# A change to a kernel

A Trainium2 kernel in raw Bass. Each change is traced through the code before it is run; then its result is given, and at the end why.

## The inputs

From the reference program:

~~~python
D_MODEL = 1024
BATCH = 1
SEQ = 512
DEPTH = 1
N_Q_HEADS = 16
N_KV_HEADS = 2
HEAD_DIM = 64
Q_GROUP = N_Q_HEADS // N_KV_HEADS
WINDOW = 128
BLOCK = 128
ATTN_W = N_Q_HEADS * HEAD_DIM
KV_W = N_KV_HEADS * HEAD_DIM
N_BUCKETS = 32
MAX_DISTANCE = 128
LRU_W = D_MODEL
LRU_BLOCKS = 8
LRU_BW = LRU_W // LRU_BLOCKS
CONV_W = 4
LRU_C = 8.0
N_EXPERTS = 16
N_GROUPS = 4
EXPERTS_PER_GROUP = N_EXPERTS // N_GROUPS
TOP_K = 2
EXPERT_FF = 512
ALPHA = (2 * DEPTH) ** 0.25
BETA = (8 * DEPTH) ** -0.25
LN_EPS = 1e-5
IN_SPLITS = (ATTN_W, KV_W, KV_W, LRU_W, LRU_W, D_MODEL, D_MODEL)
IN_W = sum(IN_SPLITS)
kernel_name = "hybrid_swa_rglru_grouped_moe_deepnorm_adaln"
~~~

The reference program's inputs, by name, type and shape:

~~~text
x: float32 [1, 512, 1024]
c: float32 [1, 1024]
ada_w: float32 [1, 1024, 6144]
ada_b: float32 [1, 6144]
w_in: float32 [1, 1024, 5376]
attn_sink: float32 [1, 16]
rel_bias: float32 [32, 16]
conv_w: float32 [1, 4, 1024]
conv_b: float32 [1, 1024]
lru_wa: float32 [1, 8, 128, 128]
lru_ba: float32 [1, 1024]
lru_wx: float32 [1, 8, 128, 128]
lru_bx: float32 [1, 1024]
lru_lambda: float32 [1, 1024]
w_out: float32 [1, 1024, 1024]
ln1_g: float32 [1, 1024]
ln1_b: float32 [1, 1024]
router_w: float32 [1024, 16]
router_b: float32 [16]
moe_w_gate: float32 [1, 16, 1024, 512]
moe_w_up: float32 [1, 16, 1024, 512]
moe_w_down: float32 [1, 16, 512, 1024]
ln2_g: float32 [1, 1024]
ln2_b: float32 [1, 1024]
~~~

## The kernel

This version passes the check below. Parts that the changes do not touch are left out, as marked.

~~~python
import math
from contextlib import ExitStack
import numpy as np
import concourse.bass as bass
from concourse import mybir
ALU = mybir.AluOpType
ACT = mybir.ActivationFunctionType
AX = mybir.AxisListType
F32 = mybir.dt.float32
F32R = mybir.dt.float32r
BF16 = mybir.dt.bfloat16
I32 = mybir.dt.int32
U32 = mybir.dt.uint32
P = 128
D = 1024
KT = D // P
T = 512
NT = T // P
NQ, HD = 16, 64
WIN = 128
NBUCKET, MAXDIST = 32, 128
NE, GRP, EPG = 16, 4, 4
FF = 512
FT = FF // P
ALPHA = 2 ** 0.25
EPS = 1e-5
LRU_C = 8.0
MASKED = -1e30
COL_Q, COL_K, COL_V, COL_LX = 0, 1024, 1152, 1280
COL_LG, COL_GA, COL_GB = 2304, 3328, 4352
TILES = ([("k", 0, COL_K), ("v", 0, COL_V)]
         + [("lx", i, COL_LX + P * i) for i in range(KT)]
         + [("q", i, COL_Q + P * i) for i in range(KT)]
         + [("lg", i, COL_LG + P * i) for i in range(KT)]
         + [("gb", i, COL_GB + P * i) for i in range(KT)]
         + [("ga", i, COL_GA + P * i) for i in range(KT)])
NPROJ = len(TILES)
AT = {(kind, i): s for s, (kind, i, _) in enumerate(TILES)}
NSLOT = NPROJ + 1
SPLITS = ([[s + 2] for s in range(39)] + [[41, 42], [43, 44], [45, 46], [47, 48], [49]])
OUT_ORDER = [(t, k) for t in range(2) for k in range(KT)] + [(2, 0), (3, 0), (2, 1), (3, 1)] + [(t, k) for t in (2, 3) for k in range(2, KT)]
NU = 16
START = [13 + (3 * n) // 2 for n in range(NU)]
UNIT_AT = {s: n for n, s in enumerate(START)}
NA2 = 16
A2_BUFS = 3
A2_AT = [3 + (10 * n) // NA2 for n in range(NA2)]
SUB = 32
NOVER = 31
NBLK = NE + NOVER
TCOL = NBLK + 5
NSLOTS = 3
C_ID, C_LOW, C_HOT, C_TOK, C_EXP, C_LT, C_GT, C_COLG, C_SEL, C_END = 0, 128, 256, 640, 644, 660, 676, 692, 693, 709
C_IOTA, C_ROW, C_FLIP = C_END, C_END + 64, C_END + 64 + P
FIRST, MORE, LAST, NUM = 0, NE, 2 * NE, 3 * NE
def constants():
    c = np.zeros((P, C_END + 64 + 2 * P), np.float32)
    c[:, C_ID:C_ID + P] = np.eye(P)
    c[:, C_LOW:C_LOW + P] = np.triu(np.ones((P, P)), 1)
    dist = np.arange(383) - 127
    exact = NBUCKET // 2
    d = np.maximum(dist, 0)
    df = np.maximum(d, 1).astype(np.float32)
    large = exact + (np.log(df / exact) / math.log(MAXDIST / exact) * (NBUCKET - exact)).astype(np.int32)
    bucket = np.where(d < exact, d, np.minimum(large, NBUCKET - 1))
    for j in range(383):
        if 0 <= dist[j] < WIN:
            c[bucket[j], C_HOT + j] = 1.0
        else:
            c[NBUCKET, C_HOT + j] = MASKED
    c[NBUCKET, C_HOT + 383] = MASKED
    c[:, C_TOK:C_TOK + NT] = np.arange(P)[:, None] + P * np.arange(NT)[None]
    c[:, C_EXP:C_EXP + NE] = np.arange(NE)
    i, j = np.arange(4)[:, None], np.arange(4)[None]
    c[:, C_LT:C_LT + 16] = np.where(i < j, 0.0, np.where(i > j, np.finfo(np.float32).tiny, 3e38)).ravel()
    c[:, C_SEL:C_SEL + NE] = np.arange(P)[:, None] % 32 == np.arange(NE)[None]
    c[:, C_COLG] = np.arange(P) // SUB
    c[:, C_IOTA:C_IOTA + 64] = np.arange(64)
    c[:, C_FLIP:C_FLIP + P] = np.eye(P)[::-1]
    c[:, C_ROW:C_ROW + P] = np.arange(P) % SUB
    return c
def hybrid_layer(nc, x, c, ada_w, ada_b, w_in, attn_sink, rel_bias, conv_w, conv_b, lru_wa, lru_ba,
                 lru_wx, lru_bx, lru_lambda, w_out, ln1_g, ln1_b, router_w, router_b, moe_w_gate,
                 moe_w_up, moe_w_down, ln2_g, ln2_b, consts, out):
    def dram(name, shape, dt=F32):
        return nc.dram_tensor(name, shape, dt, kind="Internal").ap()
# ... lines 87 to 91 left out
    with ctx:
        base = 16512
        top = [base]
        def region(nbytes):
            at = top[0]
            top[0] += nbytes
            assert top[0] <= 229344, top[0]
            return at
        def at(offset, name, shape, dt=F32):
            size = 4 * int(np.prod(shape[1:]))
            assert offset + size <= 229344, name
            return nc.alloc_sbuf_tensor_at(name, shape, dt, offset=offset), offset + size
        KB = 1024
        R_S = region(5 * KB + 768)
        R_A = region(16 * KB)
        R_B = region(16 * KB)
        R_W = region(36 * KB)
        R_Q = region(16 * KB)
        R_U = region(32 * KB)
        R_Y = region(16 * KB)
        R_Z = region(32 * KB)
        R_T = region(38 * KB)
        def small(name, shape, dt=F32):
            t, end = at(small.at, name, shape, dt)
            small.at = (end + 31) // 32 * 32
            assert small.at <= R_A
            return t
        small.at = R_S
        cst = small("cst", [P, C_END])
        ident = cst[:, C_ID:C_ID + P]
        ones = small("ones", [P, P])
        pcol = small("pcol", [P, 64])
        k8 = small("k8", [P, KT])
# ... lines 125 to 215 left out
        def route(name, shape, dt=F32):
            t, route.at = at(route.at, name, shape, dt)
            route.at = (route.at + 31) // 32 * 32
            return t
        route.at = R_A
        rw = small("rw_sb", [P, KT, 32])
        rbr = small("rbr_sb", [1, NE])
        lg_ = route("lg_", [P, NT, NE])
        sc = route("sc", [P, NT, NE])
        cge = route("cge", [P, 256])
        cgt = route("cgt", [P, 256])
        rank = route("rank", [P, NT * GRP, EPG])
        sel = route("sel", [P, NT * GRP, EPG])
        gsc = route("gsc", [P, NT, GRP])
        grank = route("grank", [P, NT, GRP])
        mm = route("mm", [P, NT, NE], BF16)
        low_b = route("low_b", [P, P], BF16)
        ones_b = route("ones_b", [P, P], BF16)
        r2 = route("r2", [P, 2, NT, NE])
        t128 = route("t128", [P, 2, NT, NE])
        cntq = route("cntq", [P, NE])
        ovc = route("ovc", [P, NE])
        ovi = route("ovi", [P, NE])
        ovs = route("ovs", [P, NE])
        ctrlf = route("ctrlf", [P, NUM + 1])
        wr = route("wr", [P, 2, NT])
        wsum = route("wsum", [P, NT])
        pr = route("pr", [P, 2, NT])
        fr = route("fr", [P, 2, NT])
        wb = route("wb", [P, 2, NT])
        yrf = route("yrf", [P, 2, NT])
        red = route("red", [P, 2, NT])
        prq = route("prq", [P, 2, NT])
        iota = route("iota", [P, 64 + P])
        at_pos = route("at_pos", [P, 2, NT, P], F32R)
        at_blk = route("at_blk", [P, 2, NT, TCOL], F32R)
        at_w = route("at_w", [P, 2, NT, TCOL])
        wtok = route("wtok", [P, 2, NT])
        assert route.at <= R_A + 16 * KB, route.at - R_A
        wgu, wdn = [], []
        for i, homes in enumerate(((R_Q, R_U + 16 * KB, R_Y), (R_Z, R_Z + 16 * KB, R_T), (R_B, R_W, R_W + 16 * KB))):
            wgu.append([at(homes[m], f"w{'gu'[m]}{i}", [P, KT, FF])[0] for m in range(2)])
            wdn.append(at(homes[2], f"wd{i}", [P, FT, D])[0])
        assert R_Z + 32 * KB == R_T and R_B + 16 * KB == R_W
        wg_first = wgu[0][0]
        wgu[0][0] = at(R_A, "wg0_later", [P, KT, FF])[0]
        o = R_T + 16 * KB
        xring = []
        for i in range(2):
            t_, o = at(o, f"xring{i}", [P, 256])
            xring.append(t_)
        xs, o = at(o, "xs", [P, KT, SUB])
        hsil, o = at(o, "hsil", [P, 256])
        h_sb, o = at(o, "h_sb", [P, FF // 4])
        hT, o = at(o, "hT", [P, FT, SUB])
        ysb = [at(R_W + 32 * KB + KB * i, f"ysb{i}", [P, 256])[0] for i in range(4)]
        gate2c, o = at(o, "gate2c", [P, 256])
        wcol, o = at(o, "wcol", [P, 64])
        g1r, o = at(o, "g1r", [P, D])
        b1r, o = at(o, "b1r", [P, D])
        idx, o = at(o, "idx", [P, TCOL], U32)
        o = (o + 31) // 32 * 32
        ctrl, o = at(o, "ctrl", [P, NUM + 1], I32)
        assert o <= R_T + 38 * KB
        g2r, _ = at(R_Q, "g2r", [P, D])
        be2r, _ = at(R_Q + 4 * KB, "be2r", [P, D])
        fsum = small("fsum", [P, NT, 3])
        fin = [[at(home + 4 * KB * i, f"fin{i}{j}", [P, D])[0] for j, home in enumerate((R_A, R_U + 16 * KB, R_Y))]
               for i in range(NT)]
        psum = ctx.enter_context(nc.psum_tensor("psum", [P, 8, 512], F32))
        bank = [psum[:, i, :] for i in range(8)]
        scores = psum[:, 2:4, :].rearrange("p a (b s) -> p a b s", b=2)
        ptps = psum[:, 4:6, :].rearrange("p a (b h q) -> p a b h q", b=2, h=2)
        XB = (1, 2, 3, 5)
        def sem(name):
            return ctx.enter_context(nc.semaphore(name))
        id_in, const_in, param_in, adab_in, small_in = (sem(n) for n in ("id_in", "const_in", "param_in", "adab_in", "small_in"))
        x_in = [sem(f"x_in{c}") for c in range(2)]
        ada1_sem = [sem(f"ada1_in{j}") for j in range(8)]
        ada2_sem = [sem(f"ada2_in{j}") for j in range(A2_BUFS)]
        raw_in = [sem(f"raw_in{i}") for i in range(3)]
        gu_in = [[sem(f"gu_in{i}_{half}") for half in range(2)] for i in range(NSLOTS)]
        dn_in = [sem(f"dn_in{i}") for i in range(NSLOTS)]
        gath = [sem(f"gath{i}") for i in range(2)]
# ... lines 300 to 309 left out
        names = """setup_done pcol_ps bvec_ps xT_ps u_even u_odd mod1_ps mod1_sb u_hi u_lo split_hi split_lo proj_ps evac
            pcol_sb exp_small dve_order c_done bvec_sb conv_done lr_ps li_ps er_done ti_done
            ix_done ta_done m2_done sqrt_done h_done sc_ps mod1_row logit_done exp_done pt_ps pt_sb o_ps pn_done
            ya_done sq_done g_arg g_tanh gelu_done yb_done y_done y_hi y_lo ada2_used
            mod2_raw mod2_row wout_ps wo_used ln_sqrt_in ln_sqrt x1_done u2_done u2T_ps u2T_sb part_ps part_sb logits_ps
            rt_exp_in rt_exp m_done pos_ps ctrl_done pool_went pe_went y_zero z_done idx_ready onehots idx_ps slotw wcol_ps
            fin_z fin_s fin_sqrt xs_rdy gu_ps silu_done h_done_m
            hT_sb d_ps y_ev fin_n fin_out v_ps v_sb idn_done pool_in t_done a2_done route_done exp_table x1_sum x1_mean""".split()
        S = {n: sem(n) for n in names}
# ... lines 319 to 325 left out
        y_v = y_d.rearrange("r (g n) -> g r n", g=4)
        def load_gate_up(sp, e, slot, half):
            ks = slice(4 * half, 4 * half + 4)
            for m, v in enumerate((wg_v, wu_v)):
                sp.dma_start(wgu[slot][m][:, ks, :], v[e][:, ks, :]).then_inc(gu_in[slot][half], 16)
        def load_down(sp, e, slot):
            for half in range(2):
                sp.dma_start(wdn[slot][:, 2 * half:2 * half + 2, :], wd_v[e][:, half, :, :]).then_inc(dn_in[slot], 16)
        @block.sync
        def _(sp):
# ... lines 336 to 338 left out
            def load_x(q):
                sp.dma_start(x_sb[:, :, 512 * q:512 * q + 512], x_v[:, :, 512 * q:512 * q + 512]).then_inc(x_in[q], 16)
            def load_tile(t):
                if t >= 3:
                    sp.wait_ge(S["split_lo"], t - 2)
                if t < NPROJ:
                    col = TILES[t][2]
                    sp.dma_start(raw[t % 3][:, :].rearrange("p (k n) -> p k n", k=KT),
                                 w_in_v[:, :, col:col + P]).then_inc(raw_in[t % 3], 16)
                else:
                    k = t - NPROJ
                    sp.dma_start(raw[t % 3][:, :], w_out[0, k * P:(k + 1) * P, :]).then_inc(raw_in[t % 3], 16)
# ... lines 351 to 358 left out
            def load_bias(hg):
                if hg >= 2:
                    sp.wait_ge(S["logit_done"], 4 * (hg - 1))
                for par in range(2):
                    src = bass.AP(bias_vec_d.tensor, (4 * hg + par) * 384, [[1, P], [2 * 384, 2], [1, 256]])
                    sp.dma_start(bias[hg % 2][:, par, :, :], src).then_inc(bias_in[hg % 2], 16)
# ... lines 365 to 385 left out
            def row_of(i):
                return mod_flat[i * D:(i + 1) * D].partition_broadcast(P)
            sp.wait_ge(S["proj_ps"], NPROJ - 2)
            sp.dma_start(gate1r[:, :], row_of(0)).then_inc(rows_in, 16)
# ... lines 390 to 396 left out
            for half in range(2):
                ks = slice(4 * half, 4 * half + 4)
                sp.dma_start(wg_first[:, ks, :], wg_v[0][:, ks, :]).then_inc(gu_in[0][half], 16)
                sp.dma_start(wgu[0][1][:, ks, :], wu_v[0][:, ks, :]).then_inc(gu_in[0][half], 16)
            load_down(sp, 0, 0)
            def piece(e, slot, m, half):
                ks = slice(4 * half, 4 * half + 4)
                sp.dma_start(wgu[slot][m][:, ks, :], (wg_v, wu_v)[m][e][:, ks, :]).then_inc(gu_in[slot][half], 16)
            for m in range(2):
                for half in range(2):
                    sp.wait_ge(S["wo_used"], 2 * m + half + 1)
                    piece(1, 1, m, half)
            for half in range(2):
                sp.wait_ge(S["wo_used"], 5 + half)
                sp.dma_start(wdn[1][:, 2 * half:2 * half + 2, :], wd_v[1][:, half, :, :]).then_inc(dn_in[1], 16)
            sp.wait_ge(S["wo_used"], KT)
            sp.dma_start(iota[:, :], consts[:, C_IOTA:C_IOTA + 64 + P]).then_inc(iota_in, 16)
            for g in range(4):
                sp.dma_start(gate2c[32 * g:32 * g + 32, :],
                             mod_flat[2 * D + 256 * g:2 * D + 256 * g + 256].partition_broadcast(32)).then_inc(ln1_in, 16)
            for half in range(2):
                piece(2, 2, 0, half)
            sp.wait_ge(S["part_ps"], 3)
            sp.wait_ge(S["fin_n"], NT)
            for t in range(2):
                sp.wait_ge(u2_st[t], 16)
            for half in range(2):
                piece(2, 2, 1, half)
            sp.wait_ge(S["u2_done"], NT)
            sp.wait_ge(u2_st[2], 16)
            load_down(sp, 2, 2)
            sp.wait_ge(S["logits_ps"], NT)
            sp.dma_start(g1r[:, :], ln1_g[0].partition_broadcast(P)).then_inc(ln1_in, 16)
            sp.dma_start(b1r[:, :], ln1_b[0].partition_broadcast(P)).then_inc(ln1_in, 16)
            sp.wait_ge(S["ctrl_done"], 1)
            sp.wait_ge(S["wcol_ps"], 1)
            sp.wait_ge(S["route_done"], 1)
            for half in range(2):
                piece(3, 0, 0, half)
            def last_block(i):
                return sp.value_load(ctrl[0:1, i], min_val=0, max_val=NBLK - 1)
            def refill(e, slot, last):
                sp.wait_ge(S["gu_ps"], last + 1)
                for half in range(2):
                    if slot > 0:
                        piece(e, slot, 0, half)
                    piece(e, slot, 1, half)
                sp.wait_ge(S["d_ps"], last + 1)
                load_down(sp, e, slot)
            with sp.Fori(1, 5) as trip:
                for slot in range(NSLOTS):
                    refill(3 * trip + slot, slot, last_block(bass.ds(3 * trip + (LAST + slot - 3), 1)))
                last = last_block(bass.ds(3 * trip + LAST, 1))
                sp.wait_ge(S["gu_ps"], last + 1)
                for half in range(2):
                    piece(3 * trip + 3, 0, 0, half)
            refill(15, 0, last_block(slice(LAST + 12, LAST + 13)))
            sp.dma_start(g2r[:, :], ln2_g[0].partition_broadcast(P)).then_inc(rows_in, 16)
            sp.dma_start(be2r[:, :], ln2_b[0].partition_broadcast(P)).then_inc(rows_in, 16)
            for t in range(NT):
                sp.wait_ge(S["fin_out"], t + 1)
                sp.dma_start(out[0, t * P:(t + 1) * P, :], fin[t][0][:, :]).then_inc(out_st, 16)
            sp.wait_ge(out_st, 16 * NT)
        @block.gpsimd
        def _(pool):
            pool.dma_start(rbs[0:NBUCKET, :], rel_bias).then_inc(S["pool_in"], 16)
            pool.dma_start(sinkt[:, :], attn_sink[0].partition_broadcast(P)).then_inc(S["pool_in"], 16)
            pool.wait_ge(S["u_lo"], 1)
            pool.dma_start(flip[:, :], consts[:, C_FLIP:C_FLIP + P]).then_inc(flip_in, 16)
            pool.wait_ge(S["proj_ps"], 1)
            for n in range(NA2):
                j, half = n // 2, n % 2
                if n == A2_BUFS:
                    for h in range(2):
                        for g in range(4):
                            lo_ = 2 * D + (4 * h + g) * 512
                            gg = (g + 2 * h) % 4
                            pool.dma_start(adab2[32 * gg:32 * gg + 32, h, :],
# ... lines 475 to 496 left out
            def gather(par):
                pool.indirect_dma_start(xring[par][:, :], None, u2_g,
                                        bass.IndirectOffsetOnAxis(ap=idn[par][:, 0:1], axis=0)).then_inc(gath[par], 16)
            for par in range(2):
                pool.tensor_copy(idn[par][:, :], idx[:, par:par + 1]).then_inc(S["idn_done"], 1)
                pool.wait_ge(S["idn_done"], par + 1)
                gather(par)
            pool.wait_ge(S["ctrl_done"], 1)
            nblk = pool.value_load(ctrl[0:1, NUM:NUM + 1], min_val=NE, max_val=NBLK)
            with pool.Fori(0, nblk, 4) as b:
                for j in range(4):
                    pool.wait_ge(S["xs_rdy"], b + (j + 1))
                    pool.sem_inc(S["pool_went"], 1)
                    pool.tensor_copy(idn[j % 2][:, :], idx[:, bass.ds(b + (j + 2), 1)]).then_inc(S["idn_done"], 1)
                    pool.wait_ge(S["idn_done"], b + (j + 3))
                    pool.sem_inc(S["pool_went"], 1)
# ... lines 513 to 527 left out
        def _(act):
            A = act.activation
            act.dma_start(ccol[:, :], c[0].rearrange("(p j) -> p j", j=8)).then_inc(small_in, 16)
            act.dma_start(cst[:, C_ID:C_ID + P], consts[:, C_ID:C_ID + P]).then_inc(id_in, 16)
            act.wait_ge(S["setup_done"], 6)
            for g in range(4):
                act.dma_start(adab1[32 * g:32 * g + 1, :], ada_b[0, g * 512:(g + 1) * 512].rearrange("(a n) -> a n", a=1))\
                    .then_inc(adab_in, 16)
            for j, (a, b) in enumerate(((conv_w[0].rearrange("j (k p) -> (j k) p", p=P), 32),
# ... lines 537 to 541 left out
                act.dma_start(prm[r:r + b, :], a).then_inc(param_in, 16)
            act.dma_start(cst[:, P:C_END], consts[:, P:C_END]).then_inc(const_in, 16)
            act.wait_ge(small_in, 16)
            A(tiny[:, 0, :], ccol[:, :], ACT.Exp, scale=-1.0).then_inc(S["exp_small"], 1)
            act.wait_ge(S["pcol_ps"], 1)
            A(pcol[:, :], bank[7][:, 0:64], ACT.Copy).then_inc(S["pcol_sb"], 1)
            act.wait_ge(S["dve_order"], 4)
            A(tiny[:, 1, :], tiny[:, 1, :], ACT.Exp).then_inc(S["exp_small"], 1)
            act.wait_ge(S["bvec_ps"], 1)
# ... lines 551 to 580 left out
            def evacuate(s):
# ... lines 582 to 599 left out
                elif kind == "gb":
                    act.wait_ge(S["gelu_done"], min(KT, KT - 1 + i))
                    if i >= 2:
                        act.wait_ge(S["yb_done"], i - 1)
                    A(gt[i % 2][:, :], b, ACT.Tanh, scale=0.5).then_inc(S["evac"], 1)
                else:
                    act.wait_ge(S["yb_done"], min(KT, KT - 1 + i))
                    if i >= 2:
                        act.wait_ge(S["y_done"], i - 1)
# ... lines 609 to 681 left out
            def ln_sqrt(t):
                act.wait_ge(S["ln_sqrt_in"], t + 1)
                A(rstd[:, t:t + 1], aggr[:, t, 1:2], ACT.Sqrt, bias=epst[:, 0:1]).then_inc(S["ln_sqrt"], 1)
            def store_u2(t):
                act.wait_ge(S["u2_done"], t + 1)
                act.dma_start(u2_d[t * P:(t + 1) * P, :], u2[t][:, :]).then_inc(u2_st[t], 16)
            def u2_columns(t):
                if t >= 2:
                    act.wait_ge(S["part_ps"], t - 1)
                for half in range(2):
                    act.wait_ge(S["u2T_ps"], 2 * t + half + 1)
                    A(u2T[t % 2][:, 4 * half:4 * half + 4, :], bank[4 + half].rearrange("p (k n) -> p k n", k=4), ACT.Copy)\
                        .then_inc(S["u2T_sb"], 1)
            def logit_parts(t):
                act.wait_ge(S["part_ps"], t + 1)
                if t >= 1:
                    act.wait_ge(S["logits_ps"], t)
                A(lgT[:, :], bank[6][:, 128:256], ACT.Copy).then_inc(S["part_sb"], 1)
# ... lines 700 to 727 left out
            def gated(b):
                act.wait_ge(S["gu_ps"], b + 1)
                A(hsil[64:128, :], psum[0:64, 0, 0:256], ACT.Silu).then_inc(S["silu_done"], 1)
            def y_store(b, q):
                act.wait_ge(S["y_ev"], b + 2)
                for g in range(4):
                    act.dma_start(y_v[g, bass.ds(b * SUB, SUB), :], ysb[q][32 * g:32 * g + 32, :]).then_inc(y_st[q], 16)
            for b in range(4):
                gated(b)
                if b >= 1:
                    y_store(b - 1, b - 1)
            act.wait_ge(S["ctrl_done"], 1)
            nblk = act.value_load(ctrl[0:1, NUM:NUM + 1], min_val=NE, max_val=NBLK)
            with act.Fori(4, nblk, 4) as b:
# ... lines 742 to 746 left out
            def moments(t):
                z, spare = fin[t][0][:, :], fin[t][1][:, :]
                act.wait_ge(S["fin_z"], t + 1)
                A(fsum[:, t, 1:2], fsum[:, t, 0:1], ACT.Copy, scale=-1.0 / D).then_inc(S["fin_s"], 1)
                act.wait_ge(S["fin_s"], 2 * t + 1)
                A(spare, z, ACT.Square, bias=fsum[:, t, 1:2], accum_out=fsum[:, t, 2:3]).then_inc(S["fin_s"], 1)
                act.wait_ge(S["fin_s"], 2 * t + 2)
                A(rstd[:, t:t + 1], fsum[:, t, 2:3], ACT.Sqrt, bias=epst[:, 0:1], scale=1.0 / D).then_inc(S["fin_sqrt"], 1)
# ... lines 755 to 759 left out
        def _(dve):
            V = nc.vector
            n_order = [0]
            def mark(ins):
                n_order[0] += 1
                ins.then_inc(S["dve_order"], 1)
                return n_order[0]
            def chain(ins):
                dve.wait_ge(S["dve_order"], mark(ins))
            V.memset(ones[:, :], 1.0).then_inc(S["setup_done"], 1)
            V.memset(adab1[:, :], 0.0).then_inc(S["setup_done"], 1)
            V.memset(rbs[NBUCKET:NBUCKET + 1, :], 1.0).then_inc(S["setup_done"], 1)
# ... lines 772 to 783 left out
            def split(t):
                dve.wait_ge(S["split_hi"], t + 1)
                if t < NPROJ:
                    r3 = raw[t % 3][:, :].rearrange("p (k n) -> p k n", k=KT)
                    V.tensor_tensor(wlo[t % 3][:, :, :], r3, whi[t % 3][:, :, :].bitcast(F32), ALU.subtract)\
                        .then_inc(S["split_lo"], 1)
                else:
                    k = t - NPROJ
                    V.tensor_tensor(wol[k][:, :], raw[t % 3][:, :], woh[k][:, :].bitcast(F32), ALU.subtract)\
                        .then_inc(S["split_lo"], 1)
# ... lines 794 to 802 left out
            def u_low(k):
                dve.wait_ge(S["u_hi"], k + 1)
                if k % 2 == 0:
                    dve.wait_ge(S["u_even"], k // 2 + 1)
                else:
                    dve.wait_ge(S["u_odd"], k // 2 + 1)
                V.tensor_tensor(ul[:, k, :], uT[:, k, :], uh[:, k, :].bitcast(F32), ALU.subtract).then_inc(S["u_lo"], 1)
            for k in range(0, KT, 2):
                dve.wait_ge(S["xT_ps"], k + 2)
# ... lines 812 to 836 left out
            for s in range(NPROJ + 2):
# ... lines 838 to 862 left out
                if n is not None:
# ... lines 864 to 870 left out
                    for a in range(2):
                        k_ = mark(V.tensor_tensor(ssb[n % 2][:, a, :, 0:hi], scores[:, a, :, 0:hi],
                                                  bias[hg % 2][:, a, :, 0:hi], ALU.add))
                    dve.wait_ge(S["dve_order"], k_)
                    chain(V.tensor_reduce(mx[:, r, :].rearrange("p (a b) -> p a b", a=2), sl, AX.X, ALU.max))
                    chain(V.scalar_tensor_tensor(negm[:, r, :], mx[:, r, :], -1.0, nsink[:, 4 * hg:4 * hg + 4],
# ... lines 877 to 948 left out
            for t in range(NT):
# ... lines 950 to 959 left out
                if t < NT - 1:
                    chain(V.scalar_tensor_tensor(z, z, ALPHA, zt[:, :], ALU.mult, ALU.add))
                    for a in range(2):
                        k_ = mark(V.bn_stats(stats[:, a, :], x1[:, t, a * 512:(a + 1) * 512]))
                    dve.wait_ge(S["dve_order"], k_)
                    V.bn_aggr(aggr[:, t, :], stats[:, :, :].rearrange("p a b -> p (a b)")).then_inc(S["ln_sqrt_in"], 1)
                    dve.wait_ge(S["ln_sqrt_in"], t + 1)
                    chain(V.scalar_tensor_tensor(zt[:, :], z, aggr[:, t, 0:1], a2r[:, :], ALU.subtract, ALU.mult))
                else:
                    V.tensor_tensor_reduce(z, z, zt[:, :], 1.0, 0.0, ALU.add, ALU.add, fsum[:, t, 0:1]).then_inc(S["x1_sum"], 1)
# ... lines 970 to 974 left out
            dve.wait_ge(S["wo_used"], KT)
            mark(V.tensor_copy(low_b[:, :], cst[:, C_LOW:C_LOW + P]))
            mark(V.tensor_copy(ones_b[:, :], ones[:, :]))
            dve.wait_ge(S["logits_ps"], NT)
            lgp = bank[6][:, 0:64].rearrange("p (t e) -> p t e", t=NT)
            b3 = [P, NT, NE]
            chain(V.tensor_reduce(red[:, 0, :], lgp, AX.X, ALU.max))
            V.tensor_tensor(lg_[:, :, :], lgp, red[:, 0, :].unsqueeze(2).to_broadcast(b3), ALU.subtract)\
                .then_inc(S["rt_exp_in"], 1)
            dve.wait_ge(S["rt_exp"], 1)
            chain(V.tensor_reduce(red[:, 1, :], sc[:, :, :], AX.X, ALU.add))
            chain(V.reciprocal(red[:, 1, :], red[:, 1, :]))
            chain(V.tensor_tensor(sc[:, :, :], sc[:, :, :], red[:, 1, :].unsqueeze(2).to_broadcast(b3), ALU.mult))
            def ranks(out3, in3, n):
                i_of = in3.unsqueeze(3).to_broadcast([P, n, 4, 4])
                j_of = in3.unsqueeze(2).to_broadcast([P, n, 4, 4])
                ge = cge[:, 0:16 * n].rearrange("p (g i j) -> p g i j", i=4, j=4)
                flat = cge[:, 0:16 * n].rearrange("p (g m) -> p g m", m=16)
                chain(V.tensor_tensor(ge, i_of, j_of, ALU.subtract))
                chain(V.tensor_tensor(flat, flat, cst[:, C_LT:C_LT + 16].unsqueeze(1).to_broadcast([P, n, 16]), ALU.is_ge))
                chain(V.tensor_reduce(out3, cge[:, 0:16 * n].rearrange("p (g i j) -> p g j i", i=4, j=4), AX.X, ALU.add))
            sc3 = sc[:, :, :].rearrange("p t (g e) -> p (t g) e", g=GRP)
            ranks(rank[:, :, :], sc3, 16)
            chain(V.scalar_tensor_tensor(sel[:, :, :], rank[:, :, :], 2.0, sc3, ALU.is_lt, ALU.mult))
            chain(V.tensor_reduce(gsc[:, :, :].rearrange("p t g -> p (t g)"), sel[:, :, :], AX.X, ALU.add))
            ranks(grank[:, :, :], gsc[:, :, :], 4)
            chain(V.tensor_scalar(grank[:, :, :], grank[:, :, :], 0.0, None, ALU.is_equal))
            gb_ = grank[:, :, :].rearrange("p t g -> p (t g)").unsqueeze(2).to_broadcast([P, 16, 4])
            for r in range(2):
                v = r2[:, r, :, :].rearrange("p t (g e) -> p (t g) e", g=GRP)
                k_ = mark(V.scalar_tensor_tensor(v, rank[:, :, :], float(r), gb_, ALU.is_equal, ALU.mult))
            dve.wait_ge(S["dve_order"], k_)
            V.tensor_tensor(mm[:, :, :], r2[:, 0, :, :], r2[:, 1, :, :], ALU.add).then_inc(S["m_done"], 1)
            two = [P, 2, NT, NE]
            def of_choice(out_, v4):
                chain(V.tensor_tensor(t128[:, :, :, :], r2[:, :, :, :], v4, ALU.mult))
                return mark(V.tensor_reduce(out_, t128[:, :, :, :], AX.X, ALU.add))
            k_ = of_choice(wr[:, :, :], sc[:, :, :].unsqueeze(1).to_broadcast(two))
            dve.wait_ge(S["dve_order"], k_)
            chain(V.tensor_tensor(wsum[:, :], wr[:, 0, :], wr[:, 1, :], ALU.add))
            chain(V.reciprocal(wsum[:, :], wsum[:, :]))
            dve.wait_ge(S["pos_ps"], 1)
            pos = bank[7][:, 0:64].rearrange("p (t e) -> p t e", t=NT)
            mark(V.tensor_scalar(cntq[:, :], bank[7][:, 64:80], 1.0 / SUB, None, ALU.mult))
            chain(V.tensor_tensor(t128[:, :, :, :], r2[:, :, :, :], pos.unsqueeze(1).to_broadcast(two), ALU.mult))
            dve.wait_ge(iota_in, 16)
            over = cge[:, 0:15 * NE].rearrange("p (e m) -> p e m", m=15)
            steps = iota[:, 1:16].unsqueeze(1)
            k_ovc = mark(V.tensor_tensor(over, cntq[:, :].unsqueeze(2).to_broadcast([P, NE, 15]),
                                         steps.to_broadcast([P, NE, 15]), ALU.is_gt))
            k_pr = mark(V.tensor_reduce(pr[:, :, :], t128[:, :, :, :], AX.X, ALU.add))
            dve.wait_ge(S["dve_order"], k_ovc)
            k_ovc = mark(V.tensor_reduce(ovc[:, :], over, AX.X, ALU.add))
            dve.wait_ge(S["dve_order"], k_pr)
            k_wb = mark(V.tensor_scalar(prq[:, :, :], pr[:, :, :], 1.0 / SUB, None, ALU.mult))
            dve.wait_ge(S["dve_order"], k_ovc)
            k_ovi = mark(V.tensor_tensor_scan(ovi[:, :], ones[:, 0:NE], ovc[:, :], 0.0, ALU.mult, ALU.add))
            dve.wait_ge(S["dve_order"], k_wb)
            within = cgt[:, 0:15 * 2 * NT].rearrange("p (m j) -> p m j", j=15)
            k_wb = mark(V.tensor_tensor(within, prq[:, :, :].rearrange("p r t -> p (r t)").unsqueeze(2).to_broadcast([P, 2 * NT, 15]),
                                        steps.to_broadcast([P, 2 * NT, 15]), ALU.is_ge))
            dve.wait_ge(S["dve_order"], k_ovi)
            k_ovs = mark(V.tensor_tensor(ovs[:, :], ovi[:, :], ovc[:, :], ALU.subtract))
            dve.wait_ge(S["dve_order"], k_wb)
            k_wb = mark(V.tensor_reduce(wb[:, :, :].rearrange("p r t -> p (r t)"), within, AX.X, ALU.add))
            dve.wait_ge(S["dve_order"], k_ovs)
            ebc = cst[:, C_EXP:C_EXP + NE]
            first = ctrlf[:, FIRST:FIRST + NE]
            k_first = mark(V.tensor_tensor(first, ovs[:, :], ebc, ALU.add))
            dve.wait_ge(S["dve_order"], k_wb)
            k_pr = mark(V.scalar_tensor_tensor(pr[:, :, :], wb[:, :, :], -float(SUB), pr[:, :, :], ALU.mult, ALU.add))
            dve.wait_ge(S["dve_order"], k_first)
            k_fr = of_choice(fr[:, :, :], first.unsqueeze(1).unsqueeze(1).to_broadcast(two))
            dve.wait_ge(S["dve_order"], k_fr)
            chain(V.tensor_tensor(fr[:, :, :], fr[:, :, :], wb[:, :, :], ALU.add))
            for t in range(NT):
                for r in range(2):
                    mark(V.tensor_scalar(at_pos[:, r, t, :], iota[:, 64:64 + P], pr[:, r, t:t + 1], None, ALU.is_equal))
                    V.tensor_scalar(at_blk[:, r, t, :], iota[:, 0:TCOL], fr[:, r, t:t + 1], cst[:, C_TOK + t:C_TOK + t + 1],
                                    ALU.is_equal, ALU.mult).then_inc(S["onehots"], 1)
            mark(V.tensor_tensor(wtok[:, :, :], wr[:, :, :], wsum[:, :].unsqueeze(1).to_broadcast([P, 2, NT]), ALU.mult))
            mark(V.tensor_copy(ctrlf[:, MORE:MORE + NE], ovc[:, :]))
            mark(V.tensor_tensor(ctrlf[:, LAST:LAST + NE], ovi[:, :], ebc, ALU.add))
            chain(V.tensor_scalar(ctrlf[:, NUM:NUM + 1], ovi[:, NE - 1:NE], float(NE), None, ALU.add))
            V.tensor_copy(ctrl[:, :], ctrlf[:, :]).then_inc(S["ctrl_done"], 1)
            dve.wait_ge(S["idx_ps"], 1)
            V.tensor_scalar(idx[:, :], bank[7][:, 128:128 + TCOL], 4.0, cst[:, C_COLG:C_COLG + 1], ALU.mult, ALU.add)\
                .then_inc(S["idx_ready"], 1)
            for t in range(NT):
                for r in range(2):
                    V.tensor_scalar(at_w[:, r, t, :], iota[:, 0:TCOL], fr[:, r, t:t + 1], wtok[:, r, t:t + 1],
                                    ALU.is_equal, ALU.mult).then_inc(S["slotw"], 1)
            chain(V.tensor_scalar(yrf[:, :, :], fr[:, :, :], float(SUB), None, ALU.mult))
            chain(V.tensor_tensor(yrf[:, :, :], yrf[:, :, :], pr[:, :, :], ALU.add))
            V.tensor_copy(yrow[:, :, :], yrf[:, :, :]).then_inc(S["route_done"], 1)
            dve.wait_ge(S["route_done"], 1)
            dve.wait_ge(S["wcol_ps"], 1)
            chain(V.tensor_copy(wcol[:, 0:TCOL], bank[7][:, 256:256 + TCOL]))
            def x_columns(n, landed):
                dve.wait_ge(gath[n], landed)
                V.transpose(xs[:, :, :].rearrange("p k i -> p (k i)"),
                            xring[n][:, :].rearrange("i (p k) -> i k p", k=KT)).then_inc(S["xs_rdy"], 1)
            def next_x_columns(b, par, landed):
                dve.wait_ge(S["gu_ps"], b + 1)
                x_columns(par, landed)
            def gate_times_up(b, again=True):
                dve.wait_ge(S["silu_done"], b + 1)
                if again:
                    dve.wait_ge(S["hT_sb"], b)
                for a in range(2):
                    V.tensor_tensor(h_sb[64 * a:64 * a + 64, :], psum[64:128, 0, P * a:P * a + P],
                                    hsil[64:128, P * a:P * a + P], ALU.mult).then_inc(S["h_done_m"], 1)
            def h_columns(b, again=True):
                dve.wait_ge(S["h_done_m"], b * 2 + 2)
                if again:
                    dve.wait_ge(S["d_ps"], b)
                V.transpose(hT[:, :, :].rearrange("p k i -> p (k i)"), h_sb[:, :].rearrange("i (p k) -> i k p", k=FT))\
                    .then_inc(S["hT_sb"], 1)
            def settle(t):
                z = x1[:, t, :]
                if t < NT - 1:
                    chain(V.scalar_tensor_tensor(z, z, aggr[:, t, 0:1], g1r[:, :], ALU.subtract, ALU.mult))
                else:
                    chain(V.scalar_tensor_tensor(z, z, fsum[:, t, 1:2], g1r[:, :], ALU.add, ALU.mult))
                V.scalar_tensor_tensor(z, z, rstd[:, t:t + 1], b1r[:, :], ALU.mult, ALU.add).then_inc(S["x1_done"], 1)
            x_columns(0, 16)
            dve.wait_ge(ln1_in, 16 * 6)
            mark(V.tensor_scalar(rstd[:, :], rstd[:, :], ALPHA, None, ALU.mult))
            chain(V.tensor_scalar(b1r[:, :], b1r[:, :], ALPHA, None, ALU.mult))
            def y_weighted(b, q, stored):
                dve.wait_ge(S["d_ps"], b + 1)
                dve.wait_ge(y_st[q], stored)
                V.scalar_tensor_tensor(ysb[q][:, :], bank[3][:, 0:256], wcol[:, bass.ds(b, 1)], gate2c[:, :],
                                       ALU.mult, ALU.mult).then_inc(S["y_ev"], 1)
            settle(0)
# ... lines 1110 to 1113 left out
            for b in range(1, NT):
# ... lines 1115 to 1118 left out
                if b + 1 < NT:
                    settle(b + 1)
            nblk = dve.value_load(ctrl[0:1, NUM:NUM + 1], min_val=NE, max_val=NBLK)
            last = dve.value_load(ctrl[0:1, LAST + NE - 1:LAST + NE], min_val=NE - 1, max_val=NBLK - 1)
            with dve.Fori(NT, nblk, 4) as b:
                for j in range(4):
# ... lines 1125 to 1135 left out
            def residual(t):
                z, ya_, yb_ = fin[t]
                dve.wait_ge(fgather[t], 32)
                if t <= 1:
                    chain(V.tensor_tensor(x1[:, t, :], x1[:, t, :], ya_[:, :], ALU.add))
                V.tensor_tensor_reduce(z[:, :], x1[:, t, :], yb_[:, :], 1.0, 0.0, ALU.add, ALU.add, fsum[:, t, 0:1])\
                    .then_inc(S["fin_z"], 1)
            def normalise(t):
                z, ya_, yb_ = fin[t]
                dve.wait_ge(S["fin_sqrt"], t + 1)
                chain(V.reciprocal(rstd[:, t:t + 1], rstd[:, t:t + 1]))
                chain(V.scalar_tensor_tensor(z[:, :], z[:, :], fsum[:, t, 1:2], g2r[:, :], ALU.add, ALU.mult))
                V.scalar_tensor_tensor(z[:, :], z[:, :], rstd[:, t:t + 1], be2r[:, :], ALU.mult, ALU.add)\
                    .then_inc(S["fin_out"], 1)
# ... lines 1150 to 1155 left out
        def _(pe):
            mmul = nc.tensor.matmul
            def modulate(j, weights, out_, done, turn=0):
                for g in range(4):
                    r = 32 * ((g + turn) % 4)
                    ins = mmul(out_[r:r + 32, :], cact[:, j:j + 1].to_broadcast([P, 32]),
                               weights[:, g * 512:(g + 1) * 512], start=(j == 0), stop=(j == 7))
                ins.then_inc(done, 1)
# ... lines 1164 to 1282 left out
            def to_router(t):
                pe.wait_ge(S["u2_done"], t + 1)
                for half in range(2):
                    if t >= 1:
                        pe.wait_ge(S["u2T_sb"], 2 * t - 1 + half)
                    for k in range(4 * half, 4 * half + 4):
                        ins = nc.tensor.transpose(psum[:, 4 + half, (k % 4) * P:(k % 4 + 1) * P],
                                                  u2[t][:, k * P:(k + 1) * P], ident)
                    ins.then_inc(S["u2T_ps"], 1)
            def logit_parts(t):
                if t == 0:
                    pe.wait_ge(late_in, 16 * 14)
                if t >= 1:
                    pe.wait_ge(S["part_sb"], t)
                for half in range(2):
                    pe.wait_ge(S["u2T_sb"], 2 * t + half + 1)
                    for g in range(4):
                        ins = mmul(psum[32 * g:32 * g + 32, 6, 128:256], rw[:, 4 * half + g, :], u2T[t % 2][:, 4 * half + g, :],
                                   start=(half == 0), stop=(half == 1), skip_group_check=True)
                ins.then_inc(S["part_ps"], 1)
            def logits(t):
                pe.wait_ge(S["part_sb"], t + 1)
                o_ = bank[6][:, t * NE:(t + 1) * NE]
                mmul(o_, ones[0:1, :], rbr[:, :], start=True, stop=False, skip_group_check=True)
                mmul(o_, lgT[:, :], cst[:, C_SEL:C_SEL + NE], start=False, stop=True, skip_group_check=True)\
                    .then_inc(S["logits_ps"], 1)
            def out_product(t, n, k):
                o_ = bank[2 * (t % 2) + n]
                a, b = yh[:, k, t * P:(t + 1) * P], yl[:, k, t * P:(t + 1) * P]
                cols = slice(n * 512, (n + 1) * 512)
                mmul(o_, a, woh[k][:, cols], start=(k == 0), stop=False)
                mmul(o_, a, wol[k][:, cols], start=False, stop=False)
                return mmul(o_, b, woh[k][:, cols], start=False, stop=(k == KT - 1))
# ... lines 1316 to 1355 left out
            def slot_weights():
                for t in range(NT):
                    for r in range(2):
                        pe.wait_ge(S["slotw"], 2 * t + r + 1)
                        ins = mmul(bank[7][:, 256:256 + TCOL], at_pos[:, r, t, :].bitcast(F32), at_w[:, r, t, :],
                                   start=(t == 0 and r == 0), stop=(t == NT - 1 and r == 1), skip_group_check=True)
                ins.then_inc(S["wcol_ps"], 1)
            slot_weights()
            def warm():
                pe.wait_ge(gu_in[0][0], 32)
                for k in range(2):
                    mmul(bank[4], ident, wg_first[:, k, :], start=True, stop=True)
            warm()
            def gate_up(b, slot, landed=None, first=False, again=True):
                gate = wg_first if first else wgu[slot][0]
                if not first or again:
# ... lines 1372 to 1374 left out
                for k in range(KT):
                    if landed is not None and k % 4 == 0:
                        pe.wait_ge(gu_in[slot][k // 4], landed)
                    for g in range(4):
                        w = (gate, wgu[slot][1])[g // 2][:, k, :].rearrange("p (a b m) -> p b a m", a=2, b=2)
                        ins = mmul(psum[32 * g:32 * g + 32, 0, 0:256].rearrange("p (a m) -> p a m", a=2), xs[:, k, :], w[:, g % 2],
                                   start=(k == 0), stop=(k == KT - 1))
                ins.then_inc(S["gu_ps"], 1)
            def down(b, slot, landed):
                pe.wait_ge(S["hT_sb"], b + 1)
                pe.wait_ge(S["y_ev"], b + 1)
                pe.wait_ge(dn_in[slot], landed)
                for k in range(FT):
                    for g in range(4):
                        ins = mmul(psum[32 * g:32 * g + 32, 3, 0:256], hT[:, k, :],
                                   wdn[slot][:, k, g * 256:(g + 1) * 256], start=(k == 0), stop=(k == FT - 1))
                ins.then_inc(S["d_ps"], 1)
            def more_blocks(first, more, slot, landed, of_first=False):
                with pe.If(more > 0):
                    with pe.Fori(0, more) as j:
                        b = first + 1 + j
                        gate_up(b, slot, first=of_first)
                        down(b - 1, slot, landed)
            gate_up(0, 0, 32, first=True, again=False)
            pe.wait_ge(S["ctrl_done"], 1)
            more = pe.value_load(ctrl[0:1, MORE:MORE + 1], min_val=0, max_val=NOVER)
            more_blocks(0, more, 0, 32, of_first=True)
# ... lines 1402 to 1414 left out
_INS = ["x", "c", "ada_w", "ada_b", "w_in", "attn_sink", "rel_bias", "conv_w", "conv_b", "lru_wa", "lru_ba",
        "lru_wx", "lru_bx", "lru_lambda", "w_out", "ln1_g", "ln1_b", "router_w", "router_b", "moe_w_gate",
        "moe_w_up", "moe_w_down", "ln2_g", "ln2_b"]
def kernel(**inputs):
# ... lines 1419 to 1422 left out
    for name in _INS + ["consts"]:
        a = constants() if name == "consts" else np.ascontiguousarray(inputs[name])
        arrays[f"in_{name}_dram"] = a
        args.append(nc.dram_tensor(f"in_{name}_dram", a.shape, mybir.dt.from_np(a.dtype), kind="ExternalInput").ap())
    out = nc.dram_tensor("out_0_dram", (1, T, D), F32, kind="ExternalOutput").ap()
# ... lines 1428 to 1431 left out
~~~

## The check

Each version is built for the chip and then run in the instruction-level simulator with its race detector on. The run must end, and the outputs must be finite and agree with the reference within bounds. A version can fail by a data race, a semaphore race, a deadlock, NaN or inf, wrong values, a read of memory that it has not written, or a refusal by the build. The simulator fills memory that was never written with NaN and refuses most reads of bytes that still belong to an earlier tile.

## Change 1, to the kernel above

~~~diff
--- before.py
+++ after.py
@@ -52,7 +52,9 @@
 NSLOTS = 3
 C_ID, C_LOW, C_HOT, C_TOK, C_EXP, C_LT, C_GT, C_COLG, C_SEL, C_END = 0, 128, 256, 640, 644, 660, 676, 692, 693, 709
 C_IOTA, C_ROW, C_FLIP = C_END, C_END + 64, C_END + 64 + P
-FIRST, MORE, LAST, NUM = 0, NE, 2 * NE, 3 * NE
+FIRST, MORE, LAST, NUM, ORDER = 0, NE, 2 * NE, 3 * NE, 3 * NE + 1
+NCTRL = ORDER + NE
+NFREE = NE - 3
 def constants():
     c = np.zeros((P, C_END + 64 + 2 * P), np.float32)
     c[:, C_ID:C_ID + P] = np.eye(P)
@@ -235,9 +237,9 @@
         t128 = route("t128", [P, 2, NT, NE])
         cntq = route("cntq", [P, NE])
         ovc = route("ovc", [P, NE])
-        ovi = route("ovi", [P, NE])
-        ovs = route("ovs", [P, NE])
-        ctrlf = route("ctrlf", [P, NUM + 1])
+        key, smaller, down2, ends, pos_e, blocks, first_e = [route(n, [P, NE]) for n in
+                                                             ("key", "smaller", "down2", "ends", "pos_e", "blocks", "first_e")]
+        ctrlf = route("ctrlf", [P, NCTRL])
         wr = route("wr", [P, 2, NT])
         wsum = route("wsum", [P, NT])
         pr = route("pr", [P, 2, NT])
@@ -275,7 +277,7 @@
         b1r, o = at(o, "b1r", [P, D])
         idx, o = at(o, "idx", [P, TCOL], U32)
         o = (o + 31) // 32 * 32
-        ctrl, o = at(o, "ctrl", [P, NUM + 1], I32)
+        ctrl, o = at(o, "ctrl", [P, NCTRL], I32)
         assert o <= R_T + 38 * KB
         g2r, _ = at(R_Q, "g2r", [P, D])
         be2r, _ = at(R_Q + 4 * KB, "be2r", [P, D])
@@ -431,8 +433,11 @@
             sp.wait_ge(S["ctrl_done"], 1)
             sp.wait_ge(S["wcol_ps"], 1)
             sp.wait_ge(S["route_done"], 1)
+            def expert_at(i):
+                return sp.value_load(ctrl[0:1, i], min_val=3, max_val=NE - 1)
+            e = expert_at(slice(ORDER + 3, ORDER + 4))
             for half in range(2):
-                piece(3, 0, 0, half)
+                piece(e, 0, 0, half)
             def last_block(i):
                 return sp.value_load(ctrl[0:1, i], min_val=0, max_val=NBLK - 1)
             def refill(e, slot, last):
@@ -445,12 +450,15 @@
                 load_down(sp, e, slot)
             with sp.Fori(1, 5) as trip:
                 for slot in range(NSLOTS):
-                    refill(3 * trip + slot, slot, last_block(bass.ds(3 * trip + (LAST + slot - 3), 1)))
+                    e = expert_at(bass.ds(3 * trip + (ORDER + slot), 1))
+                    refill(e, slot, last_block(bass.ds(3 * trip + (LAST + slot - 3), 1)))
+                e = expert_at(bass.ds(3 * trip + (ORDER + 3), 1))
                 last = last_block(bass.ds(3 * trip + LAST, 1))
                 sp.wait_ge(S["gu_ps"], last + 1)
                 for half in range(2):
-                    piece(3 * trip + 3, 0, 0, half)
-            refill(15, 0, last_block(slice(LAST + 12, LAST + 13)))
+                    piece(e, 0, 0, half)
+            e = expert_at(slice(ORDER + NE - 1, ORDER + NE))
+            refill(e, 0, last_block(slice(LAST + 12, LAST + 13)))
             sp.dma_start(g2r[:, :], ln2_g[0].partition_broadcast(P)).then_inc(rows_in, 16)
             sp.dma_start(be2r[:, :], ln2_b[0].partition_broadcast(P)).then_inc(rows_in, 16)
             for t in range(NT):
@@ -1027,24 +1035,40 @@
             k_ovc = mark(V.tensor_reduce(ovc[:, :], over, AX.X, ALU.add))
             dve.wait_ge(S["dve_order"], k_pr)
             k_wb = mark(V.tensor_scalar(prq[:, :, :], pr[:, :, :], 1.0 / SUB, None, ALU.mult))
+            ebc = cst[:, C_EXP:C_EXP + NE]
+            free = slice(3, NE)
             dve.wait_ge(S["dve_order"], k_ovc)
-            k_ovi = mark(V.tensor_tensor_scan(ovi[:, :], ones[:, 0:NE], ovc[:, :], 0.0, ALU.mult, ALU.add))
+            k_key = mark(V.scalar_tensor_tensor(key[:, :], ovc[:, :], float(NE), ebc, ALU.mult, ALU.add))
+            mark(V.tensor_scalar(blocks[:, :], ovc[:, :], 1.0, None, ALU.add))
+            mark(V.tensor_copy(pos_e[:, 0:3], ebc[:, 0:3]))
             dve.wait_ge(S["dve_order"], k_wb)
             within = cgt[:, 0:15 * 2 * NT].rearrange("p (m j) -> p m j", j=15)
             k_wb = mark(V.tensor_tensor(within, prq[:, :, :].rearrange("p r t -> p (r t)").unsqueeze(2).to_broadcast([P, 2 * NT, 15]),
                                         steps.to_broadcast([P, 2 * NT, 15]), ALU.is_ge))
-            dve.wait_ge(S["dve_order"], k_ovi)
-            k_ovs = mark(V.tensor_tensor(ovs[:, :], ovi[:, :], ovc[:, :], ALU.subtract))
+            dve.wait_ge(S["dve_order"], k_key)
+            among = [P, NFREE, NFREE]
+            over_f = cge[:, 0:NFREE * NFREE].rearrange("p (e f) -> p e f", f=NFREE)
+            k_s = mark(V.tensor_tensor(over_f, key[:, free].unsqueeze(2).to_broadcast(among),
+                                       key[:, free].unsqueeze(1).to_broadcast(among), ALU.is_gt))
             dve.wait_ge(S["dve_order"], k_wb)
             k_wb = mark(V.tensor_reduce(wb[:, :, :].rearrange("p r t -> p (r t)"), within, AX.X, ALU.add))
-            dve.wait_ge(S["dve_order"], k_ovs)
-            ebc = cst[:, C_EXP:C_EXP + NE]
-            first = ctrlf[:, FIRST:FIRST + NE]
-            k_first = mark(V.tensor_tensor(first, ovs[:, :], ebc, ALU.add))
+            dve.wait_ge(S["dve_order"], k_s)
+            k_s = mark(V.tensor_reduce(smaller[:, free], over_f, AX.X, ALU.add))
             dve.wait_ge(S["dve_order"], k_wb)
             k_pr = mark(V.scalar_tensor_tensor(pr[:, :, :], wb[:, :, :], -float(SUB), pr[:, :, :], ALU.mult, ALU.add))
-            dve.wait_ge(S["dve_order"], k_first)
-            k_fr = of_choice(fr[:, :, :], first.unsqueeze(1).unsqueeze(1).to_broadcast(two))
+            dve.wait_ge(S["dve_order"], k_s)
+            k_d = mark(V.tensor_scalar(down2[:, free], smaller[:, free], -2.0, float(2 * NFREE - 1), ALU.mult, ALU.add))
+            mark(V.tensor_scalar(ends[:, free], smaller[:, free], 0.0, float(NFREE), ALU.is_equal, ALU.mult))
+            dve.wait_ge(S["dve_order"], k_d)
+            chain(V.scalar_tensor_tensor(down2[:, free], smaller[:, free], 2.0, down2[:, free], ALU.mult, ALU.min))
+            chain(V.scalar_tensor_tensor(pos_e[:, free], down2[:, free], 2.0, ends[:, free], ALU.add, ALU.add))
+            square = [P, NE, NE]
+            earlier = cge[:, 0:NE * NE].rearrange("p (e f) -> p e f", f=NE)
+            chain(V.tensor_tensor(earlier, pos_e[:, :].unsqueeze(2).to_broadcast(square),
+                                  pos_e[:, :].unsqueeze(1).to_broadcast(square), ALU.is_gt))
+            chain(V.tensor_tensor(earlier, earlier, blocks[:, :].unsqueeze(1).to_broadcast(square), ALU.mult))
+            chain(V.tensor_reduce(first_e[:, :], earlier, AX.X, ALU.add))
+            k_fr = of_choice(fr[:, :, :], first_e[:, :].unsqueeze(1).unsqueeze(1).to_broadcast(two))
             dve.wait_ge(S["dve_order"], k_fr)
             chain(V.tensor_tensor(fr[:, :, :], fr[:, :, :], wb[:, :, :], ALU.add))
             for t in range(NT):
@@ -1052,14 +1076,11 @@
                     mark(V.tensor_scalar(at_pos[:, r, t, :], iota[:, 64:64 + P], pr[:, r, t:t + 1], None, ALU.is_equal))
                     V.tensor_scalar(at_blk[:, r, t, :], iota[:, 0:TCOL], fr[:, r, t:t + 1], cst[:, C_TOK + t:C_TOK + t + 1],
                                     ALU.is_equal, ALU.mult).then_inc(S["onehots"], 1)
-            mark(V.tensor_tensor(wtok[:, :, :], wr[:, :, :], wsum[:, :].unsqueeze(1).to_broadcast([P, 2, NT]), ALU.mult))
-            mark(V.tensor_copy(ctrlf[:, MORE:MORE + NE], ovc[:, :]))
-            mark(V.tensor_tensor(ctrlf[:, LAST:LAST + NE], ovi[:, :], ebc, ALU.add))
-            chain(V.tensor_scalar(ctrlf[:, NUM:NUM + 1], ovi[:, NE - 1:NE], float(NE), None, ALU.add))
-            V.tensor_copy(ctrl[:, :], ctrlf[:, :]).then_inc(S["ctrl_done"], 1)
+            k_tok = mark(V.tensor_tensor(wtok[:, :, :], wr[:, :, :], wsum[:, :].unsqueeze(1).to_broadcast([P, 2, NT]), ALU.mult))
             dve.wait_ge(S["idx_ps"], 1)
             V.tensor_scalar(idx[:, :], bank[7][:, 128:128 + TCOL], 4.0, cst[:, C_COLG:C_COLG + 1], ALU.mult, ALU.add)\
                 .then_inc(S["idx_ready"], 1)
+            dve.wait_ge(S["dve_order"], k_tok)
             for t in range(NT):
                 for r in range(2):
                     V.tensor_scalar(at_w[:, r, t, :], iota[:, 0:TCOL], fr[:, r, t:t + 1], wtok[:, r, t:t + 1],
@@ -1067,6 +1088,16 @@
             chain(V.tensor_scalar(yrf[:, :, :], fr[:, :, :], float(SUB), None, ALU.mult))
             chain(V.tensor_tensor(yrf[:, :, :], yrf[:, :, :], pr[:, :, :], ALU.add))
             V.tensor_copy(yrow[:, :, :], yrf[:, :, :]).then_inc(S["route_done"], 1)
+            at_place = cge[:, 0:NE * NE].rearrange("p (q e) -> p q e", e=NE)
+            picked = cgt[:, 0:NE * NE].rearrange("p (q e) -> p q e", e=NE)
+            chain(V.tensor_tensor(at_place, pos_e[:, :].unsqueeze(1).to_broadcast(square),
+                                  ebc.unsqueeze(2).to_broadcast(square), ALU.is_equal))
+            for col, of_expert in ((ORDER, ebc), (MORE, ovc[:, :]), (FIRST, first_e[:, :])):
+                chain(V.tensor_tensor(picked, at_place, of_expert.unsqueeze(1).to_broadcast(square), ALU.mult))
+                chain(V.tensor_reduce(ctrlf[:, col:col + NE], picked, AX.X, ALU.add))
+            chain(V.tensor_tensor(ctrlf[:, LAST:LAST + NE], ctrlf[:, FIRST:FIRST + NE], ctrlf[:, MORE:MORE + NE], ALU.add))
+            chain(V.tensor_scalar(ctrlf[:, NUM:NUM + 1], ctrlf[:, LAST + NE - 1:LAST + NE], 1.0, None, ALU.add))
+            V.tensor_copy(ctrl[:, :], ctrlf[:, :]).then_inc(S["ctrl_done"], 1)
             dve.wait_ge(S["route_done"], 1)
             dve.wait_ge(S["wcol_ps"], 1)
             chain(V.tensor_copy(wcol[:, 0:TCOL], bank[7][:, 256:256 + TCOL]))
~~~

### Trace

1. Diff in order.
 - Constants: `ORDER` = 49, `NCTRL` = 65, `NFREE` = 13.
 - `ovi` and `ovs` leave. Seven [P, 16] tensors join the R_A route area. `ctrlf` and `ctrl` grow from 49 to 65 columns.
 - Sync queue: the expert number is now read from `ctrl[ORDER+place]`.
 - DVE: keys, ranks and places replace the scan. `ovc`, `cge` and `cgt` are reused.
 - DVE: the `ctrlf` build and `ctrl_done` move behind `idx_ps` and `route_done`. `k_tok` gets a wait.

2. Route space in bytes.
 - `lg_` through `t128`: 256+256+1024+1024+256+256+64+64+256+512+512+512+512 = 5504.
 - `cntq` and `ovc` add 128, the seven new tensors 448, and `ctrlf` 260 rounded to 288, giving 6368.
 - `wr` through `prq` are eight padded to 32, giving 6624. `iota` adds 768, `at_pos` 4096, `at_blk` and `at_w` 1664 each, and `wtok` 32.
 - The total is 14848 of 16384, so the assert holds.

3. `ctrl` space. From R_T + 16384, `xring` through `idx` take 2048+1024+1024+512+512+1024+256+4096+4096+208 = 14800, aligned to 14816. With `ctrl` at 260 the end is 15076 of 22528. `ctrl` is written later than before, so old contents of its extra 64 bytes are no nearer.

4. Do the places form a permutation? `key = 16*ovc + e` is distinct, and `smaller` counts lower keys, s = 0..12. `down2` = min(2s, 25-2s).
 - s=0: 0+2+13 = 15.
 - s=1..6: 4, 6, 8, 10, 12, 14.
 - s=7: min(14, 11)+2 = 13. s=8..12: 11, 9, 7, 5, 3.
 - Every place from 3 to 15 occurs once. Experts 0 to 2 keep places 0 to 2 through the `pos_e[:, 0:3]` copy, matching the weights already loaded statically.

5. Block numbers. `earlier[e,f]` is pos[e] > pos[f], times `blocks[f]` = ovc[f]+1, summed over f. This is the number of blocks ahead of expert e. `fr` takes it by expert and adds `wb`. The numbers are disjoint runs, and place 0 starts at 0, as `more_blocks(0, ...)` assumes.

6. Control columns. `at_place[q,e]` = (pos_e[e] == q). The three reductions over e give ORDER, MORE and FIRST by place.
 - `LAST` = FIRST + MORE is the last block of a place: with one block, MORE = 0 and LAST = FIRST.
 - `NUM` = LAST[15]+1 equals 16 plus the sum of `ovc`, the old value.
 - Columns 0..15, 16..31, 32..47, 48 and 49..64 are all written before the copy to `ctrl`, so none of the 65 is unwritten.

7. Same-engine reads after writes. The Trainium skill (VectorE: DVE Perf Modes) says that the pipeline drain does not make these safe without a semaphore. Each new one is checked.
 - `key` and `blocks` read `ovc` after `wait_ge(dve_order, k_ovc)`.
 - `over_f` reads `key` after `k_key`. `smaller` is reduced after `k_s`.
 - `down2` and `ends` read `smaller` after the second `k_s`. The in-place `min` follows `k_d`.
 - `ends` carries an earlier mark than the `min`, whose `chain` waits for it, so `pos_e` sees it.
 - `blocks` and `pos_e[:, 0:3]` have marks far below that chain.
 - `first_e` is chained before `of_choice`.

8. Does reuse of scratch clash? `over_f` overwrites `cge` columns 0..168, last read by the `ovc` reduction, whose mark `k_ovc` was waited for. `earlier` uses all 256 columns after the `smaller` reduction completed. `at_place` comes after `earlier` was reduced and chained. `picked` takes `cgt`, whose last reader, the `wb` reduction, has mark `k_wb`, waited for before `pr`. Each pass over `picked` is chained twice. None overlaps.

9. The removed block held a chain that also ordered `wtok` before `at_w`. The added `dve.wait_ge(S["dve_order"], k_tok)` does so now. `wr`, `wsum` and `fr` were chained before. The missing wait suspected here is present.

10. Can the moved `ctrl_done` make a cycle? DVE waits for `idx_ps` before raising it. The printed tensor-engine wait for `ctrl_done` stands after `slot_weights()` and `gate_up(0, ...)`. The index product lies in left-out lines and needs `onehots`, raised before DVE waits. `slot_weights` needs `slotw`, raised after that wait but before `ctrl_done`. Pool issues its first two gathers before its wait for `ctrl_done`. ACT waits only after blocks 0 to 3, whose work DVE serves after raising it. No printed edge returns to DVE before `ctrl_done`.

11. R_A becomes `wg0_later`. Sync loads place 3's gate there after `ctrl_done`, `wcol_ps` and `route_done`. The late control arithmetic also reads R_A after `route_done`: could the load strike it? `ctrl_done` is now on the final copy, the last DVE reader of the route area, and its inputs were chained. `wcol_ps` covers the tensor engine's reads of `at_pos` and `at_w`. Afterwards DVE reads bank 7, `wcol`, `xring`, `x1` and other tensors, none of them a tensor of the route area. The first load is ordered after all printed readers.

12. Sync loop. Before it, ORDER+3 gives place 3's gate.
 - Trip 1 reads ORDER+3, +4, +5 with LAST+0, +1, +2, then ORDER+6 with LAST+3 for the gate.
 - Trip 2 starts at ORDER+6, matching the gate already loaded in slot 0.
 - Trip 4 reads ORDER+12, +13, +14 and then ORDER+15. The final refill uses ORDER+15 with LAST+12.
 - Highest index 49+15 = 64 is inside `ctrl`. Values 3..15 meet `min_val=3, max_val=NE - 1`. Piece counts per semaphore are unchanged, so `landed` values still fit.

13. Operands. The additions are fp32 SBUF elementwise operations and free-axis reductions on DVE, up to three dimensions, all starting at partition 0. Dynamic expert indexing already existed through `3 * trip + slot`. Two live loaded values per refill raise sync register use; the printed lines show no limit reached.

14. Weighing. No fault was found in places, order or space. The riskiest new access is the late use of `cge`, `cgt` and `ctrlf` in R_A against the `wg0_later` load, closed by `sp.wait_ge(S["ctrl_done"], 1)` with `ctrl_done` on the last copy. What remains open is the left-out tensor-engine code that consumes FIRST and MORE, and register use. The forecast is a pass.

Verdict before the run: it passes the check (chance of passing: 85 in 100).

### Result

The version passed the check. It also gave the right result on a Trainium2 chip.

## Why change 1 passed

A near version failed with a data race:

~~~text
RaceCondition: Single-core race (core 0)
READ(wtok_188) without proper synchronization with prior op WRITE(wtok_188) which is DVE instruction #500, but this READ is only synchronized with DVE instructions through #499.
Prior Instruction I-2844 : DVE TensorTensor out=[dt.float32@wtok_188_set:[[8, 128], [1, 8]]] in=[dt.float32@wr_176_set:[[8, 128], [1, 8]], dt.float32@wsum_177_set:[[4, 128], [0, 2], [1, 4]]] op=AluOpType.mult  update:S[dve_order]++1
[cut]
~~~

From that version to this one:

~~~diff
--- before.py
+++ after.py
@@ -1077,8 +1077,9 @@
                     V.tensor_scalar(at_blk[:, r, t, :], iota[:, 0:TCOL], fr[:, r, t:t + 1], cst[:, C_TOK + t:C_TOK + t + 1],
                                     ALU.is_equal, ALU.mult).then_inc(S["onehots"], 1)
-            mark(V.tensor_tensor(wtok[:, :, :], wr[:, :, :], wsum[:, :].unsqueeze(1).to_broadcast([P, 2, NT]), ALU.mult))
+            k_tok = mark(V.tensor_tensor(wtok[:, :, :], wr[:, :, :], wsum[:, :].unsqueeze(1).to_broadcast([P, 2, NT]), ALU.mult))
             dve.wait_ge(S["idx_ps"], 1)
             V.tensor_scalar(idx[:, :], bank[7][:, 128:128 + TCOL], 4.0, cst[:, C_COLG:C_COLG + 1], ALU.mult, ALU.add)\
                 .then_inc(S["idx_ready"], 1)
+            dve.wait_ge(S["dve_order"], k_tok)
             for t in range(NT):
                 for r in range(2):
~~~

The easiest thing to break was the order of `wtok` before `at_w`. In the passing kernel `wtok` was written under `mark`, and three instructions later `chain(V.tensor_scalar(ctrlf[:, NUM:NUM + 1], ...` waited on a later `dve_order` value, which also covered `wtok`. The change moves that control arithmetic behind the `at_w` loop, so the chain no longer stands between writer and reader. The wait on `idx_ps` does not replace it: its increment follows the one-hot products, issued before `wtok`.

The line that now closes the gap is `dve.wait_ge(S["dve_order"], k_tok)`. The near version lacks it and differs in nothing else that matters. Its message names the write of `wtok_188` as DVE instruction #500, a `TensorTensor` of `wr` and `wsum`, and says that the read is synchronized only through #499. The message does not print the reader; it is likely the first `at_w` product, which takes `wtok[:, r, t:t + 1]`.

The rule is in the message and in the Trainium skill's page on VectorE, which says that the drain does not make a same-engine read after a write safe. That page also says that one intervening DVE op removes the stale read it measured, and the `idx` write stands between here; the near version on a chip is not run.

The late control columns are safe because `ctrl_done` sits on the final copy, before the load into `wg0_later`.

The trace in hindsight. The forecast was right. Step 9 decided it: it found the chain that left with the removed block and the `k_tok` wait that replaces it. Step 11 closed the other real risk, the reuse of R_A. Recounted: the route area is 14848 of 16384 bytes, `ctrl` ends at 15076 of 22528, the places fill 3 to 15 once each, and the highest control index is 64 of 65 columns. Step 10 rested in part on the left-out index product and step 13 on unseen register use. The pass settles both doubts for the build and the simulated input, along with the left-out code that consumes the control columns; the stated chip run gave the right result as well.

To carry over. When a block with a chained wait is moved later on the same VectorE queue, list every earlier write which that wait also covered, and check that each one's next reader is still behind a wait or an explicit drain that covers it.
